# A change to a kernel

A Trainium2 kernel in Tile. Each change is traced through the code before it is run; then its result is given, and at the end why.

## The inputs

From the reference program:

~~~python
D_MODEL = 1024
BATCH = 1
SEQ = 512
DEPTH = 2
HEAD_DIM = 64
HG_W = D_MODEL // 4
HG_HEADS = HG_W // HEAD_DIM
NSA_W = D_MODEL // 2
NSA_HEADS = NSA_W // HEAD_DIM
NSA_GQA = 4
NSA_KV_HEADS = NSA_HEADS // NSA_GQA
KV_W = NSA_KV_HEADS * HEAD_DIM
GM_W = D_MODEL - HG_W - NSA_W
GM_HEADS = GM_W // HEAD_DIM
D_MIX = HG_W + NSA_W + GM_W
IN_COLS = 4 * HG_W + NSA_W + 6 * KV_W + 3 * NSA_HEADS + 2 * GM_W
D_FF = 4 * D_MODEL
ROPE_THETA = 10000.0
HGRN_CHUNK = 64
CMP_LEN = 32
CMP_STRIDE = 16
CMP_HIDDEN = 256
SLC_BLOCK = 64
SLC_TOPN = 16
WINDOW = 512
Q_BLOCK = 128
GMLP_CHUNK = 128
DN_ALPHA = (2 * DEPTH) ** 0.25
DN_BETA = (8 * DEPTH) ** -0.25
NEG = -1e30
BIG = 1e30
F_MIN = 1e-30
kernel_name = 'hymba_style_hgrn2_nsa_gmlp_deepnorm_adaln'
_first_inputs = setup_inputs
_narrow_inputs = setup_inputs
~~~

The reference program's inputs, by name, type and shape:

~~~text
x: float32 [1, 512, 1024]
c: float32 [1, 1024]
positions: int32 [1, 512]
w_in: float32 [2, 1024, 2840]
w_o: float32 [2, 1024, 1024]
hgrn_lower_bounds: float32 [2, 256]
hgrn_norm_w: float32 [2, 64]
cmp_pe_k: float32 [2, 32, 64]
cmp_w1_k: float32 [2, 2048, 256]
cmp_w2_k: float32 [2, 256, 64]
cmp_pe_v: float32 [2, 32, 64]
cmp_w1_v: float32 [2, 2048, 256]
cmp_w2_v: float32 [2, 256, 64]
gmlp_norm_w: float32 [2, 256]
gmlp_norm_b: float32 [2, 256]
gmlp_w_s: float32 [2, 4, 128, 128]
gmlp_b_s: float32 [2, 4, 128]
w_ff1: float32 [2, 1024, 4096]
w_ff2: float32 [2, 4096, 1024]
w_ada: float32 [2, 1024, 6144]
b_ada: float32 [2, 6144]
ln1_w: float32 [2, 1024]
ln1_b: float32 [2, 1024]
ln2_w: float32 [2, 1024]
ln2_b: float32 [2, 1024]
~~~

## The kernel

This version passes the check below. Parts that the changes do not touch are left out, as marked.

~~~python
import bisect
import heapq
import math
from contextlib import ExitStack
import numpy as np
import concourse.bass as bass
import concourse.tile as tile
from concourse import mybir
from concourse._compat import with_exitstack
F32 = mybir.dt.float32
R32 = mybir.dt.float32r
BF = mybir.dt.bfloat16
I32 = mybir.dt.int32
U8 = mybir.dt.uint8
AF = mybir.ActivationFunctionType
OP = mybir.AluOpType
AX = mybir.AxisListType
S = 512
D = 1024
L = 2
NT = S // 128
KD = D // 128
INC = 2840
DFF = 4096
HD = 64
ALPHA = float((2 * L) ** 0.25)
NEG = -1e30
C_HQ, C_HI, C_NQ, C_KC, C_KW, C_GU = 0, 512, 1024, 1536, 2048, 2328
NBLK = 31
BOOST = 700
# ... lines 31 to 65 left out
class VT:
    def __init__(self, cls, shape, dt, name, base=None, lim=None):
        self.res = [x for x in (cls, lim) if x is not None]
        self.q = {}
        self.cls, self.shape, self.dt, self.name, self.base = cls, tuple(shape), dt, name, base
        self.writers, self.readers = [], []
        self.left = 0
        self.slot = self.slot_ap = None
        self.order = None
        self.bank_end, self.bank_eng = 0.0, None
        self.last_end = 0.0
    def view(self):
        n = int(np.prod(self.shape[1:]))
        return VA(self, 0, self.shape[0], np.arange(n).reshape(self.shape[1:]), self.dt, ())
class VA:
    __slots__ = ("vt", "p0", "p1", "idx", "dt", "chain")
    def __init__(self, vt, p0, p1, idx, dt, chain):
        self.vt, self.p0, self.p1, self.idx, self.dt, self.chain = vt, p0, p1, idx, dt, chain
    @property
    def shape(self):
        return (self.p1 - self.p0,) + self.idx.shape
    def __getitem__(self, key):
        if not isinstance(key, tuple):
            key = (key,)
        s = key[0]
        a, b, st = s.indices(self.p1 - self.p0)
        assert st == 1
        idx = self.idx[key[1:]] if len(key) > 1 else self.idx
        if not isinstance(idx, np.ndarray):
            idx = np.asarray(idx)
        return VA(self.vt, self.p0 + a, self.p0 + b, idx, self.dt, self.chain + (("get", key),))
    def rearrange(self, pattern, **sizes):
        return VA(self.vt, self.p0, self.p1, _np_rearrange(self.idx, pattern, sizes), self.dt,
                  self.chain + (("re", pattern, sizes),))
    def to_broadcast(self, shape):
        return VA(self.vt, self.p0, self.p1, np.broadcast_to(self.idx, shape[1:]), self.dt,
                  self.chain + (("bc", list(shape)),))
    def bitcast(self, dt):
        return VA(self.vt, self.p0, self.p1, self.idx, dt, self.chain + (("cast", dt),))
    def region(self):
        f = self.idx
        if f.size == 0:
            return (self.p0, self.p1, 0, 0)
        first = f[(0,) * f.ndim]
        last = f[(-1,) * f.ndim]
        return (self.p0, self.p1, int(first), int(last) + 1)
    def real(self):
        vt = self.vt
        ap = vt.slot_ap
        for c in self.chain:
            if c[0] == "get":
                ap = ap[c[1]]
            elif c[0] == "re":
                ap = ap.rearrange(c[1], **c[2])
            elif c[0] == "bc":
                ap = ap.to_broadcast(c[1])
            else:
                ap = ap.bitcast(c[1])
        return ap
def _overlap(a, b):
    return a[0] < b[1] and b[0] < a[1] and a[2] < b[3] and b[2] < a[3]
class Op:
    __slots__ = ("ahead", "alts", "port", "deps", "eng_no", "place", "prio", "seq", "reads", "writes", "succ", "nd", "ready", "vts", "newv", "eng", "end",
                 "tabs", "banks", "done")
ALT_WAIT = 500.0
AHEAD = dict(adaq=1e9, wraw=1e9, adaw=400, x0=1e9, rows=1e9, posi=1e9)
AHEAD_ELSE = 200
NFILL = 1
OPEN_V, OPEN_G = 69.0, 147.0
WAIT = 62.0
ROUNDS = 6
LAT = {"PE": dict(PE=0.0, V=200.0, A=200.0, G=200.0, SP=200.0),
       "V": dict(PE=200.0, V=115.0, A=130.0, G=160.0, SP=150.0),
       "A": dict(PE=230.0, V=145.0, A=130.0, G=170.0, SP=150.0),
       "G": dict(PE=200.0, V=70.0, A=70.0, G=70.0, SP=100.0),
       "SP": dict(PE=100.0, V=0.0, A=0.0, G=0.0, SP=0.0)}
STEPS = (1, 1, 2, 2, 2)
F0SHIFT = 0
HSHIFT = -300
RSHIFT = -100
NAM = 4
PSW = 600
HAM = 4096 / 1.2
WBOOST = 400
WBOOSTH = 0
TABLES = {"Exp": (0, 6, 22), "Tanh": (0, 2, 8, 10, 11, 12, 18, 19, 20), "Sigmoid": (2, 21), "Ln": (5, 6),
          "Silu": (18,), "Sin": (9, 18, 19)}
class Eng:
    def __init__(self, plan, name):
        self.plan, self.name = plan, name
    def __getattr__(self, method):
        def f(*a, **k):
            return self.plan.op([(self.name, method, a, k)])
        return f
class Plan:
    def __init__(self, nc, static_tile, psum_classes):
        self.nc, self.static_tile = nc, static_tile
        self.ops = []
        self.classes = {}
        self.psum = set(psum_classes)
        self.shift = 0.0
        self.lims = {}
        self.PE, self.V, self.A, self.G, self.SP = (Eng(self, n) for n in ("PE", "V", "A", "G", "SP"))
        self.handles = {"PE": nc.tensor, "V": nc.vector, "A": nc.scalar, "G": nc.gpsimd, "SP": nc.sync}
    def add_class(self, name, n, width, pool):
        self.classes[name] = dict(free=[(0.0, i) for i in range(n)], pool=pool, width=width, queue=[], n=n)
    def tile(self, cls, shape, dt, name, lim=None):
        assert cls in self.classes, cls
        return VT(cls, shape, dt, name, lim=lim if lim is not None else self.lims.get(name)).view()
    def limit(self, name, n):
        self.add_class("#" + name, n, 0, None)
        self.lims[name] = "#" + name
    def static(self, ap, shape, dt, name):
        v = VT(None, shape, dt, name)
        v.slot_ap = ap
        return v.view()
    def cost(self, eng, method, a, k):
        vas = [x for x in list(a) + list(k.values()) if isinstance(x, VA)]
        out = k.get("out", a[0] if a else None)
        n = max(int(v.idx.size) for v in vas)
        ps = [v.vt.cls in self.psum for v in vas]
        if eng == "PE":
            if method == "transpose":
                return (a[1].p1 - a[1].p0) / 1.2 + 2.5
            n = max(int(a[2].idx.size), 32)
            if a[2].dt == F32:
# ... lines 192 to 223 left out
    def shares(self, eng, method, a, k):
        if eng == "G":
            return method not in ("memset", "iota")
        if eng != "V" or method == "memset":
            return False
        out = k.get("out", a[0] if a else None)
        ins = [x for x in list(a[1:]) + [x for n, x in k.items() if n != "out"] if isinstance(x, VA)]
        ins = [v for v in ins if v.vt.cls not in self.psum and (v.idx.size > 1 or out.idx.size == 1)]
        if method in ("tensor_copy", "tensor_scalar"):
            return bool(ins) and out.vt.cls not in self.psum
        return len(ins) > 1
    def op(self, alts, also=()):
# ... lines 236 to 287 left out
        for vt in o.vts:
# ... lines 289 to 305 left out
        return o
    def schedule(self, rounds=ROUNDS):
        keep = [(o, o.nd) for o in self.ops]
        tiles = {vt: vt.left for o in self.ops for vt in o.vts}
        free = {n: list(c["free"]) for n, c in self.classes.items()}
        best = None
        def reset():
            for o, nd in keep:
                o.nd, o.ready, o.done = nd, 0.0, False
            for vt, n in tiles.items():
                vt.left, vt.slot, vt.q = n, None, {}
                vt.bank_end, vt.bank_eng, vt.last_end = 0.0, None, 0.0
            for n, c in self.classes.items():
                c["free"] = list(free[n])
# ... lines 320 to 327 left out
        for vt, slot in best[2]:
# ... lines 329 to 364 left out
    def shift_need(need, lo, hi, by):
        need[lo:hi] = [n + by for n in need[lo:hi]]
    def place_all(self):
        T = {e: 0.0 for e in ("PE", "V", "A", "G", "SP")}
# ... lines 369 to 400 left out
        INF = float("inf")
        def push(o):
            for i, alt in enumerate(o.alts):
                heapq.heappush(pend[alt[0]], (o.ready, o.seq, i, o))
# ... lines 405 to 435 left out
        def bank_time(o, e):
            return max([vt.bank_end for vt in o.banks if vt.bank_eng != e], default=0.0)
        def port_time(o, ai, e):
            if e not in port or not o.port[ai]:
                return 0.0
            return port["G"] - OPEN_V if e == "V" else port["V"] - OPEN_G
# ... lines 442 to 597 left out
    def place(self, vt):
        pool, width = self.classes[vt.cls]["pool"], self.classes[vt.cls]["width"]
        n = int(np.prod(vt.shape[1:]))
        t = pool.tile([128, width], vt.dt, name="%s_%d" % (vt.name, vt.slot), tag="%s%d" % (vt.cls, vt.slot))
        ap = t[:vt.shape[0], :n]
        if len(vt.shape) > 2:
            names = ["d%d" % i for i in range(len(vt.shape) - 1)]
            ap = ap.rearrange("p (%s) -> p %s" % (" ".join(names), " ".join(names)),
                              **dict(zip(names, vt.shape[1:])))
        vt.slot_ap = ap
    def emit(self, order):
        for o, ai in order:
            e, method, a, k = o.alts[ai]
            for vt in o.vts:
                if vt.slot_ap is None:
                    self.place(vt)
            a = [x.real() if isinstance(x, VA) else x for x in a]
            k = {n: (x.real() if isinstance(x, VA) else x) for n, x in k.items()}
            getattr(self.handles[e], method)(*a, **k)
@with_exitstack
def trunk(ctx: ExitStack, tc: tile.TileContext, I, out, depth=L):
    nc = tc.nc
    x, c, positions = I["x"], I["c"], I["positions"]
    def dram(t, off, ap):
        return bass.AP(tensor=t.tensor, offset=t.offset + off, ap=ap)
    cp = ctx.enter_context(tc.tile_pool(name="sb", bufs=1))
    pp = ctx.enter_context(tc.tile_pool(name="psum", bufs=1, space=bass.MemoryType.PSUM))
    dp = ctx.enter_context(tc.tile_pool(name="scratch", bufs=1, space=bass.MemoryType.DRAM))
    plan = Plan(nc, None, ("ps",))
    V, A, G, PE, SP = plan.V, plan.A, plan.G, plan.PE, plan.SP
    NRAW, NT2 = 6, 80
    def slots(cls, n, width, pool=cp):
        plan.add_class(cls, n, width, pool)
    slots("t2", NT2, 512)
# ... lines 632 to 636 left out
    def big(shape=(128, 512), dt=F32, name="t2"):
        return plan.tile("t2", shape, dt, name)
    def pair(dt=R32, name="pair"):
        return big(dt=dt, name=name), big(dt=dt, name=name)
    def small(shape, name, bufs, dt=F32):
        if name not in plan.classes:
            slots(name, bufs, int(np.prod(shape[1:])))
        return plan.tile(name, shape, dt, name)
    def static(shape, dt, name):
        return plan.static(cp.tile(list(shape), dt, name=name), shape, dt, name)
    def ps(shape=(128, 512), dt=F32, name="ps"):
        return plan.tile("ps", shape, dt, name)
    def acc_bank(tag="acc"):
        return plan.tile("ps", (128, 512), F32, "acc")
    ident = static([128, 128], F32, "ident")
    G.memset(ident, 0.0)
    G.affine_select(ident, ident, pattern=[[-1, 128]], compare_op=OP.not_equal, fill=1.0, base=0, channel_multiplier=1)
    identb = static([128, 128], BF, "identb")
    V.tensor_copy(identb, ident)
    ones = static([128, 128], F32, "ones")
# ... lines 657 to 673 left out
    bada = bcol.rearrange("p (l v k) -> p l v k", l=2, v=6)
# ... lines 675 to 683 left out
    G.affine_select(mtmp, zeros, pattern=[[-1, 128]], compare_op=OP.is_ge, fill=NEG, base=0, channel_multiplier=1)
# ... lines 685 to 691 left out
    cvalid = static([128, 1], F32, "cvalid")
# ... lines 693 to 697 left out
    G.iota(ti, pattern=[[1, 128]], base=0, channel_multiplier=0)
    si = static([128, 1], I32, "si")
    G.iota(si, pattern=[[1, 1]], base=0, channel_multiplier=1)
# ... lines 701 to 706 left out
        V.tensor_scalar(tsh, ti, lv, None, op0=OP.logical_shift_right)
# ... lines 708 to 728 left out
    MAGIC = 12582912.0
    TWO_PI = 2.0 * math.pi
# ... lines 731 to 733 left out
    PI_S = 3.1415925
    for shift, dst in ((0.0, sin2), (0.25, cos2)):
        V.tensor_scalar(kk, ang, 1.0 / TWO_PI, shift, op0=OP.mult, op1=OP.add)
        V.tensor_scalar(kk, kk, MAGIC, None, op0=OP.add)
# ... lines 738 to 759 left out
    V.tensor_scalar(bsh, bsc, 0.5, None, op0=OP.mult)
# ... lines 761 to 774 left out
    G.memset(mhalf, -0.5)
    def rsqrt(dst, src, scale, eps):
        n = src.shape[1]
        G.tensor_scalar(dst, src, scale, eps, op0=OP.mult, op1=OP.add)
        G.tensor_tensor(dst, dst, mhalf[:, :n], op=OP.pow)
    def scale_rows(t, c1):
        plan.op([("G", "tensor_scalar", (t, t, c1, 1.0), dict(op0=OP.mult, op1=OP.mult)),
                 ("V", "tensor_scalar", (t, t, c1, None), dict(op0=OP.mult)),
                 ("A", "activation", (t, t, AF.Copy), dict(scale=c1))])
    def vg(method, *a):
        plan.op([("V", method, a, {}), ("G", method, a, {})])
    def gv(method, *a):
        plan.op([("G", method, a, {}), ("V", method, a, {})])
    def copy(dst, src):
        plan.op([("A", "activation", (dst, src, AF.Copy), {}), ("V", "tensor_copy", (dst, src), {})])
    def split(dst_hi, dst_lo, src, pool=False):
        copy(dst_hi, src)
        hi = dst_hi.bitcast(F32)
        alts = [("V", "tensor_sub", (dst_lo, src, hi), {})]
        if pool:
            alts.append(("G", "tensor_sub", (dst_lo, src, hi), {}))
        plan.op(alts)
    def wunit(w, off, rowlen, ncols=512, nk=2, held=""):
        raw = plan.tile("raw", (128, 2, 512), F32, "wraw")
        SP.dma_start(raw[:, :nk, :ncols], dram(w, off, [[rowlen, 128], [128 * rowlen, nk], [1, ncols]]))
        out = []
        keep, plan.shift = plan.shift, plan.shift - (WBOOSTH if held else WBOOST)
        for k in range(nk):
            hi, lo = big((128, 512), R32, "whi" + held), big((128, 512), R32, "wlo" + held)
            split(hi[:, :ncols], lo[:, :ncols], raw[:, k, :ncols], True)
            out.append((hi, lo))
        plan.shift = keep
        return out
    def mm3(o, lh, ll, rh, rl, start, stop, **kw):
        PE.matmul(o, lh, rh, start=start, stop=False, **kw)
        PE.matmul(o, lh, rl, start=False, stop=False, **kw)
        PE.matmul(o, ll, rh, start=False, stop=stop, **kw)
    def k_steps(n, steps):
        u = 0
        for nk in steps or (2,) * (n // 2):
            yield u, nk
            u += nk
    def tok_steps(xT, w, off, rowlen, ncols, kt, evac, steps=None):
        n = len(kt)
        per = 1 if ncols > 256 else 2
        banks = [acc_bank() for _ in range(NT // per)]
        out = [banks[j // per][:, j % per * 256:j % per * 256 + ncols] for j in range(NT)]
        kw = dict(skip_group_check=True) if per > 1 else {}
        for u, nk in k_steps(n, steps):
            wk = wunit(w, off + u * 128 * rowlen, rowlen, ncols, nk)
            for j in range(NT):
                for k in range(nk):
                    t = xT[kt[u + k]]
                    mm3(out[j], t[0][:, j * 128:(j + 1) * 128], t[1][:, j * 128:(j + 1) * 128],
                        wk[k][0][:, :ncols], wk[k][1][:, :ncols], u + k == 0 and j % per == 0, u + k == n - 1, **kw)
                if u + nk == n and j % per == per - 1:
                    for jj in range(j - per + 1, j + 1):
                        evac(jj, out[jj])
            yield
# ... lines 834 to 846 left out
    def tok_serial(xT, w, off, rowlen, kt, evac, rows=None, parts=None):
# ... lines 848 to 851 left out
        for j in range(NT):
            if parts and j == NT - 1:
                for c0, c1, ev in parts:
                    b = acc_bank()[:, :c1 - c0]
                    for k in range(n):
                        t = xT[kt[k]]
                        mm3(b, t[0][:, j * 128:], t[1][:, j * 128:], wk[k][0][:, c0:c1], wk[k][1][:, c0:c1],
                            k == 0, k == n - 1)
                    ev(c0, c1, b)
                break
            b = acc_bank()
# ... lines 863 to 867 left out
    def col_halves(xT, w, off, rowlen, kt, evac, first):
        banks = [acc_bank() for _ in range(4)]
        wk = []
        kw = dict(skip_group_check=True)
        for u in range(0, first, 2):
            wk += wunit(w, off + u * 128 * rowlen, rowlen)
        for th in range(2):
            ts = slice(th * 256, th * 256 + 256)
            for k in range(first):
                for j in range(4):
                    t = xT[kt[k]]
                    mm3(banks[j][:, ts], wk[k][0][:, j * 128:(j + 1) * 128], wk[k][1][:, j * 128:(j + 1) * 128],
                        t[0][:, ts], t[1][:, ts], k == 0 and th == 0, False, **kw)
        for u in range(first, KD, 2):
            wk = wunit(w, off + u * 128 * rowlen, rowlen)
            for j in range(4):
                for k in range(2):
                    t = xT[kt[u + k]]
                    mm3(banks[j], wk[k][0][:, j * 128:(j + 1) * 128], wk[k][1][:, j * 128:(j + 1) * 128],
                        t[0], t[1], False, u + k == KD - 1, **kw)
                if u == KD - 2:
                    evac(j, banks[j])
    def run(*gens):
        gens = list(gens)
        while gens:
            for g in list(gens):
                if next(g, "end") == "end":
                    gens.remove(g)
    def tok_group(*a):
        run(tok_steps(*a))
    def col_group(*a):
        run(col_steps(*a))
    def bcast_row(t, off, n, tl):
        SP.dma_start(tl, dram(t, off, [[0, 128], [1, n]]))
    def ada_accs(l, parts, c0, n):
        accs = [big(name="adacc")[:, :n] for _ in parts]
        nk = max(512 // n, 2)
        for u in range(0, KD, nk):
            for (v, eng), acc in zip(parts, accs):
                raw = plan.tile("raw", (128, 2, 512), F32, "adaw") if n == 512 else big((128, nk, n), name="adaq")
                SP.dma_start(raw, dram(I["w_ada"], l * D * 6 * D + u * 128 * 6 * D + v * D + c0,
                                       [[6 * D, 128], [128 * 6 * D, nk], [1, n]]))
                for k in range(u, u + nk):
                    s_ = silc[:, k:k + 1]
                    w = raw[:, k - u]
                    t = acc if k == 0 or eng == "V" else big(name="adat")[:, :n]
                    if eng == "A":
                        A.activation(t, w, AF.Copy, scale=s_)
                    elif eng == "G":
                        G.tensor_scalar(t, w, s_, 1.0, op0=OP.mult, op1=OP.mult)
                    elif k == 0:
                        V.tensor_scalar(acc, w, s_, None, op0=OP.mult)
                    else:
                        V.scalar_tensor_tensor(acc, w, s_, acc, op0=OP.mult, op1=OP.add)
                    if k and eng != "V":
                        G.tensor_add(acc, acc, t)
        return accs
    def ada_cols(l, v, c0, acc, dst):
        nb = acc.shape[1] // 128
        p = ps()[:, :nb * 128]
        for b in range(nb):
            PE.transpose(p[:, b * 128:(b + 1) * 128], acc[:, b * 128:(b + 1) * 128], ident)
        t = small([128, 4], "adat4", 4)[:, :nb]
        V.tensor_reduce(t, p.rearrange("p (b k) -> p b k", k=128), axis=AX.X, op=OP.add)
        V.tensor_add(dst, t, bada[:, l, v, c0 // 128:c0 // 128 + nb])
    def ada_row(l, v, eng="V"):
        gs = []
        for half in range(2):
            g = big(name="grow")
            bcast_row(I["b_ada"], l * 6 * D + v * D + half * 512, 512, g)
            acc, = ada_accs(l, [(v, eng)], half * 512, 512)
            p = ps()
            if eng == "V":
                hi, lo = pair(name="adas")
                split(hi, lo, acc, True)
                PE.matmul(p, onesr, hi, start=True, stop=False)
                PE.matmul(p, onesr, lo, start=False, stop=True)
            else:
                PE.matmul(p, ones, acc, start=True, stop=True)
            V.scalar_tensor_tensor(g, p, 1.0, g, op0=OP.add, op1=OP.add)
            gs.append(g)
            yield gs
    def ada_scale_shift(l, vsh, vsc, lw, lbias, steps=(4, 4), engs=("V", "V")):
        sb = small([128, 2, 8], "adasb", 3)
        yield sb
        for b, nb in k_steps(KD, steps):
            h = slice(b, b + nb)
            accs = ada_accs(l, [(vsh, engs[0]), (vsc, engs[1])], b * 128, nb * 128)
            if lw is None:
                for m, bias in ((1, bada1), (0, bada[:, l, vsh, :])):
                    p = ps()[:, :nb]
                    for i in range(nb):
                        PE.matmul(p[:, i:i + 1], accs[m][:, i * 128:(i + 1) * 128], ones[:, 0:1], start=True, stop=True)
                    V.tensor_add(sb[:, 1 - m, h], p, bias[:, h])
                yield sb
                continue
            tmp = small([128, 2, 4], "adatmp", 2)[:, :, :nb]
            for m, v in enumerate((vsh, vsc)):
                ada_cols(l, v, b * 128, accs[m], tmp[:, m])
            V.scalar_tensor_tensor(sb[:, 0, h], tmp[:, 1], 1.0, lw[:, h], op0=OP.add, op1=OP.mult)
            V.scalar_tensor_tensor(sb[:, 1, h], tmp[:, 1], 1.0, lbias[:, h], op0=OP.add, op1=OP.mult)
            V.tensor_add(sb[:, 1, h], sb[:, 1, h], tmp[:, 0])
            yield sb
    def affine_cols(f, p, sb, k):
        sc, sh = sb[:, 0, k:k + 1], sb[:, 1, k:k + 1]
        plan.op([("A", "activation", (f, p, AF.Identity), dict(bias=sh, scale=sc)),
                 ("V", "tensor_scalar", (f, p, sc, sh), dict(op0=OP.mult, op1=OP.add))])
    def hT_tile(p, sb, k):
        t = pair(name="hT")
        f = big(name="hf32")
        affine_cols(t[0], p, sb, k)
        affine_cols(f, p, sb, k)
        hi = t[0].bitcast(F32)
        plan.op([("V", "tensor_sub", (t[1], f, hi), {}), ("G", "tensor_sub", (t[1], f, hi), {})])
        return t
    def make_hT(yn, sb):
        hT = [pair(name="hT") for _ in range(KD)]
        keep = plan.shift
        for th in range(2):
            plan.shift = keep + (HSHIFT if th == 0 else 0)
            ts = slice(th * 256, th * 256 + 256)
            for k in range(KD):
                p = ps()[:, :256]
                for j in (1, 0):
                    PE.transpose(p[:, j * 128:(j + 1) * 128], yn[2 * th + j][k // 4][:, (k % 4) * 128:(k % 4 + 1) * 128],
                                 ident)
                f = big((128, 256), name="hf32")
                affine_cols(f, p, sb, k)
                plan.op([("V", "tensor_copy", (hT[k][0][:, ts], f), {}),
                         ("A", "activation", (hT[k][0][:, ts], f, AF.Copy), {})])
# ... lines 998 to 1000 left out
    def layer_norm_rows(r, stats):
        mv = small([128, 4], "lnmv", 4)
        V.bn_aggr(mv[:, 0:2], stats)
        rsqrt(mv[:, 2:3], mv[:, 1:2], 1.0, 1e-5)
        for h in range(2):
            V.tensor_scalar(r[h], r[h], mv[:, 0:1], mv[:, 2:3], op0=OP.subtract, op1=OP.mult)
    def rope(src, nh, j, dst, dup=False):
        s3 = src.rearrange("p (h d) -> p h d", d=64)
        if dup:
# ... lines 1010 to 1023 left out
    def layer(l, yn, xd, sb1, rest, mods):
# ... lines 1025 to 1048 left out
        def ev_hqf(j, p):
            if j < 2:
                th = big(name="act512")
                A.activation(th, p, AF.Tanh, scale=0.5)
                V.scalar_tensor_tensor(hgq[j], th, 1.0, p, op0=OP.add, op1=OP.mult)
            else:
                A.activation(hgs[j - 2], p, AF.Sigmoid)
                A.activation(hgk[j - 2], p, AF.Sigmoid, scale=-1.0)
# ... lines 1057 to 1085 left out
        def more():
            plan.shift = RSHIFT
            next(rest, None)
            plan.shift = 0
        fq, fk = hgq, hgk
        F_MIN = 1e-30
# ... lines 1092 to 1161 left out
        def beside(steps, every):
            for n, _ in enumerate(steps):
                if n % every == every - 1:
                    next(rec, None)
# ... lines 1166 to 1170 left out
        more()
        KhS = small([128, 2, 544], "KhS", 1, R32)
        KlS = small([128, 2, 544], "KlS", 1, R32)
        KhW = [big(dt=R32, name="KhW") for _ in range(2)]
        KlW = [big(dt=R32, name="KlW") for _ in range(2)]
        Vt = [big((128, 2, 2, 128), R32, name="Vt") for _ in range(NT)]
        KV2 = [[big(name="KV2") for _ in range(2)] for _ in range(2)]
        def keys(j, kind, kr):
# ... lines 1179 to 1182 left out
            if kind == 0:
                sl = slice(32 + 128 * j, 160 + 128 * j)
                A.activation(KhS[:, :, sl], src, AF.Copy)
                V.tensor_sub(KlS[:, :, sl], src, KhS[:, :, sl].bitcast(F32))
            else:
                sl = slice(128 * j, 128 + 128 * j)
                for g in range(2):
                    A.activation(KhW[g][:, sl], src[:, g], AF.Copy)
                    V.tensor_sub(KlW[g][:, sl], src[:, g], KhW[g][:, sl].bitcast(F32))
        def values(j, kind, src):
            s3 = src.rearrange("p (g d) -> p g d", g=2)
            A.activation(Vt[j][:, kind, :, 0:64], s3, AF.Copy)
            V.tensor_sub(Vt[j][:, kind, :, 64:128], s3, Vt[j][:, kind, :, 0:64].bitcast(F32))
# ... lines 1196 to 1204 left out
                PE.transpose(p2[:, m * 128:(m + 1) * 128], kr[m], ident)
            for m in range(2):
                for g in range(2):
                    src = p2[g * 64:(g + 1) * 64, m * 128:(m + 1) * 128]
                    A.activation(KV2[m][g][0:64, 128 * j:128 * j + 128], src, AF.Copy)
                    s0 = 1 if j == 0 else 0
                    A.activation(KV2[m][g][64:128, 128 * j + s0 - 1:128 * j + 127], src[:, s0:], AF.Copy)
        beside(tok_steps(hT, w_in, win0 + C_KC, INC, 512, kt, ev_kv), 2)
        more()
        gates = small([128, NT, 24], "gates", 2)
        def ev_kw(j, p):
            kr = big((128, 256), name="krope")
            rope(p[:, 0:128], 2, j, kr, dup=True)
            values(j, 1, p[:, 128:256])
            A.activation(gates[:, j], p[:, 256:280], AF.Tanh, scale=0.5)
            V.tensor_scalar(gates[:, j], gates[:, j], 0.5, 0.5, op0=OP.mult, op1=OP.add)
            keys(j, 1, kr)
        beside(tok_steps(hT, w_in, win0 + C_KW, INC, 280, kt, ev_kw), 2)
        run(rec)
        vc = [None, None]
        def gelu2(dst, src, n, tag):
            a = big(name="gel")
            npart = src.shape[0]
            a = a[:npart, :n]
            A.activation(a, src, AF.Square)
            V.tensor_scalar(a, a, 0.044715, 1.0, op0=OP.mult, op1=OP.add)
            (V.tensor_mul if src.vt.cls == "ps" else lambda *z: vg("tensor_mul", *z))(a, a, src)
            A.activation(a, a, AF.Tanh, scale=math.sqrt(2.0 / math.pi))
            V.scalar_tensor_tensor(dst, a, 1.0, src, op0=OP.add, op1=OP.mult)
        pe_cols = small([128, 2, 16], "pecol", 2)
        per = big((16, 2, 128), name="perow")
        for m, nm in enumerate(("cmp_pe_k", "cmp_pe_v")):
            SP.dma_start(per[:, m, :], dram(I[nm], l * 32 * 64, [[128, 16], [1, 128]]))
        pp_ = ps()
        for m in range(2):
            PE.transpose(pp_[:, 16 * m:16 * m + 16], per[:, m, :], ident[:16, :16])
        V.tensor_copy(pe_cols.rearrange("p a b -> p (a b)"), pp_[:, :32])
        for m, (n1, n2) in enumerate((("cmp_w1_k", "cmp_w2_k"), ("cmp_w1_v", "cmp_w2_v"))):
            w2 = big((128, 2, 2, 64), name="cw2")
            for r in range(2 - m):
                SP.dma_start(w2[:, :, r, :], dram(I[n2], l * 256 * 64, [[64, 128], [128 * 64, 2], [1, 64]]))
            ph = ps()
            for q4 in range(4):
                w1 = plan.tile("raw", (128, 4, 256), F32, "cw1")
                SP.dma_start(w1, dram(I[n1], l * 2048 * 256 + q4 * 512 * 256,
                                           [[256, 128], [128 * 256, 4], [1, 256]]))
                blk = big((128, 4, 2, NBLK), name="cblk")
                for g in range(2):
                    kv = KV2[m][g].rearrange("p (n r) -> p r n", r=16)
                    pec = pe_cols[:, m, 4 * q4:4 * q4 + 4].rearrange("p (r o) -> p r o", o=1).to_broadcast([128, 4, NBLK])
                    a0 = (8 * q4) % 16
                    n0 = (8 * q4) // 16
                    vg("tensor_add", blk[:, :, g, :], kv[:, a0:a0 + 7:2, n0:n0 + NBLK], pec)
                for r in range(4):
                    lp = 4 * q4 + r
# ... lines 1260 to 1262 left out
            gelu2(hid, ph[:62, :256], 256, "")
            pt = ps()
            for hh in range(2):
                PE.transpose(pt[:, hh * 62:hh * 62 + 62], hid[:, hh * 128:(hh + 1) * 128], ident[:62, :62])
            hidT = big((128, 2, 62), name="chidT")
            A.activation(hidT.rearrange("p a b -> p (a b)"), pt[:, :124], AF.Copy)
            po = ps()
            if m == 0:
                for hh in range(2):
                    PE.matmul(po[:, :62], w2[:, hh].rearrange("p r d -> p (r d)"), hidT[:, hh],
                              start=hh == 0, stop=hh == 1)
                src = po[:, :62].rearrange("p (g n) -> p g n", g=2)
                A.activation(KhS[:, :, 0:31], src, AF.Copy, scale=0.5)
                A.activation(KhS[:, :, 31:32], zero2, AF.Copy)
                V.scalar_tensor_tensor(KlS[:, :, 0:31], src, 0.5, KhS[:, :, 0:31].bitcast(F32), op0=OP.mult,
                                       op1=OP.subtract)
                V.tensor_copy(KlS[:, :, 31:32], zero2)
            else:
                for g in range(2):
                    vc[g] = big((128, 128), R32, name="vc")
                    G.memset(vc[g].bitcast(F32), 0.0)
                    for hh in range(2):
                        PE.matmul(po[:31, g * 64:(g + 1) * 64], hidT[:, hh, g * 31:(g + 1) * 31], w2[:, hh, 0, :],
                                  start=hh == 0, stop=hh == 1)
                for g in range(2):
                    src = po[:31, g * 64:(g + 1) * 64]
                    for h in range(4):
                        r_ = slice(32 * h, 32 * h + 31)
                        A.activation(vc[g][r_, 0:64], src, AF.Copy, scale=0.5)
                        V.scalar_tensor_tensor(vc[g][r_, 64:128], src, 0.5, vc[g][r_, 0:64].bitcast(F32),
                                               op0=OP.mult, op1=OP.subtract)
        hv_ = [big((128, 2, 256), name="hv") for _ in range(2)]
        hgg_ = [big((128, 2, 256), name="hgg") for _ in range(2)]
# ... lines 1296 to 1300 left out
        V.tensor_scalar(nwh, nwt, 0.5, None, op0=OP.mult)
        def ev_hi(j, p):
            A.activation(hv[j], p, AF.Copy, scale=0.5)
        def ev_hg(j, p):
            th = big((128, 256), name="act256")
            A.activation(th, p, AF.Tanh, scale=0.5)
            V.scalar_tensor_tensor(hgg[j], th, 1.0, p, op0=OP.add, op1=OP.mult)
            g3 = hgg[j].rearrange("p (h d) -> p h d", h=4)
            vg("tensor_mul", g3, g3, nwh[:, None, :].to_broadcast([128, 4, 64]))
        gmu = [big((128, NT, 128), name="gmu") for _ in range(2)]
        gmv = [big((128, NT, 128), name="gmv") for _ in range(2)]
        gnw = big((128, 2, 256), name="gnw")
        bcast_row(I["gmlp_norm_w"], l * 256, 256, gnw[:, 0])
        bcast_row(I["gmlp_norm_b"], l * 256, 256, gnw[:, 1])
        def ev_gu(j, p):
            gx = big((128, 256), name="gx")
            A.activation(gx, p, AF.Copy)
            ge = big((128, 256), name="ge")
            gelu2(ge, gx, 256, "")
            for k in range(2):
                copy(gmu[k][:, j], ge[:, k * 128:(k + 1) * 128])
        def ev_gv(j, p):
            gx = big((128, 256), name="gx")
            A.activation(gx, p, AF.Copy)
            ge = big((128, 256), name="ge")
            gelu2(ge, gx, 256, "")
            st = small([128, 6], "gst", 2)
            V.bn_stats(st, ge)
            mv = small([128, 4], "gmv4", 2)
            V.bn_aggr(mv[:, 0:2], st)
            rsqrt(mv[:, 2:3], mv[:, 1:2], 1.0, 4e-5)
            V.tensor_scalar(ge, ge, mv[:, 0:1], mv[:, 2:3], op0=OP.subtract, op1=OP.mult)
            vg("tensor_mul", ge, ge, gnw[:, 0])
            for k in range(2):
                vg("tensor_add", gmv[k][:, j], ge[:, k * 128:(k + 1) * 128], gnw[:, 1, k * 128:(k + 1) * 128])
        def fillers():
            for c0, ev in ((C_HI, ev_hi), (C_HI + 256, ev_hg), (C_GU + 256, ev_gv), (C_GU, ev_gu)):
                yield from tok_steps(hT, w_in, win0 + c0, INC, 256, kt, ev)
        filler = fillers()
        mixT = [None] * KD
        for k in range(2, 6):
            mixT[k] = pair(name="mixT")
        def att_unit(g, i):
            n = 128 * (i + 1)
            Ps = []
            Pc = small([128, 4, 32], "Pc", 4)
            nm = small([128, 4, 3], "amax", NAM)
            sm = small([128, 4, 3], "asum", NAM)
            for h in range(4):
                q = qs[g, i][:, h, :]
                dg = 32 + 128 * i
                p0 = ps(name="aps")
                if i < 3:
                    lo0, n0 = 0, 32 + n
                else:
                    lo0, n0 = 32, n
                Pt = (big(name="P0"), big(name="P1"))
                need = Pt + (Pc, nm, sm)
                plan.op([("PE", "matmul", (p0[:, :n0], q, KhS[:, g, lo0:32 + n]), dict(start=True, stop=False))],
                        also=need)
                PE.matmul(p0[:, :n0], q, KlS[:, g, lo0:32 + n], start=False, stop=False)
                PE.matmul(p0[:, n0 - 128:n0], identb, mneg, start=False, stop=i == 3)
                if i < 3:
                    PE.matmul(p0[:, 0:32], identb, cneg[:, i, :], start=False, stop=True)
                    pcm = p0[:, 0:32]
                else:
                    p2 = ps(name="aps")
                    pcm = p2[:, 0:32]
                    plan.op([("PE", "matmul", (pcm, q, KhS[:, g, 0:32]), dict(start=True, stop=False))], also=need)
                    PE.matmul(pcm, q, KlS[:, g, 0:32], start=False, stop=False)
                    PE.matmul(pcm, identb, cneg[:, i, :], start=False, stop=True)
                p1 = ps(name="aps")
                plan.op([("PE", "matmul", (p1[:, :n], q, KhW[g][:, :n]), dict(start=True, stop=False))], also=need)
                PE.matmul(p1[:, :n], q, KlW[g][:, :n], start=False, stop=False)
                PE.matmul(p1[:, n - 128:n], identb, mneg, start=False, stop=True)
                srcs = (p0[:, n0 - n:n0], p1[:, :n], pcm)
                for m in range(3):
                    V.tensor_reduce(nm[:, h, m:m + 1], srcs[m], axis=AX.X, op=OP.max, negate=True)
                dsts = (Pt[0][:, :n], Pt[1][:, :n], Pc[:, h])
                for m in range(3):
                    A.activation(dsts[m], srcs[m], AF.Exp, bias=nm[:, h, m:m + 1],
                                 accum_out=sm[:, h, m:m + 1])
                Ps.append(Pt)
            cf = small([128, 4, 3], "acoef", 4)
            V.reciprocal(cf, sm)
            gt = gates[:, i, 12 * g:12 * g + 12].rearrange("p (h m) -> p h m", m=3)
            V.tensor_mul(cf[:, :, 0:1], cf[:, :, 0:1], gt[:, :, 1:2])
            V.tensor_mul(cf[:, :, 1:2], cf[:, :, 1:2], gt[:, :, 2:3])
            V.tensor_mul(cf[:, :, 2:3], cf[:, :, 2:3], gt[:, :, 0:1])
            if i == 0:
                V.tensor_scalar(cf[:, :, 2:3], cf[:, :, 2:3], cvalid, None, op0=OP.mult)
            for h in range(4):
                for m in range(2):
                    scale_rows(Ps[h][m][:, :n], cf[:, h, m:m + 1])
            gv("tensor_mul", Pc, Pc, cf[:, :, 2:3].to_broadcast([128, 4, 32]))
            po = ps(name="aps")
            for kt_ in range(i + 1):
                for m in range(2):
                    pt = ps(name="aps")
                    for h in range(4):
                        PE.transpose(pt[:, h * 128:(h + 1) * 128], Ps[h][m][:, kt_ * 128:(kt_ + 1) * 128], ident)
                    th, tl = pair(name="PT")
                    split(th, tl, pt)
                    lhs = Vt[kt_][:, m, g, :]
                    PE.matmul(po, lhs, th, start=kt_ + m == 0, stop=False, skip_group_check=True)
                    PE.matmul(po, lhs, tl, start=False, stop=False, skip_group_check=True)
            pt = ps(name="aps")[:, :128]
            PE.transpose(pt, Pc.rearrange("p h n -> p (h n)"), ident)
            th, tl = pcT[g]
            for h in range(4):
                r_, c_ = slice(32 * h, 32 * h + 32), slice(128 * h, 128 * h + 128)
                split(th[r_, c_], tl[r_, c_], pt[r_])
            PE.matmul(po, vc[g], th, start=False, stop=False, skip_group_check=True)
            PE.matmul(po, vc[g], tl, start=False, stop=True, skip_group_check=True)
            o32 = big((128, 2, 128), name="o32")
            pv = po.rearrange("p (a b t) -> p a b t", a=2, b=2)
            A.activation(o32[0:64], pv[64:128, :, 0, :], AF.Copy)
            A.activation(o32[64:128], pv[64:128, :, 1, :], AF.Copy)
            V.tensor_add(o32[0:64], pv[0:64, :, 0, :], o32[0:64])
            V.tensor_add(o32[64:128], pv[0:64, :, 1, :], o32[64:128])
            for a in range(2):
                t = mixT[2 + 2 * g + a]
                split(t[0][:, i * 128:(i + 1) * 128], t[1][:, i * 128:(i + 1) * 128], o32[:, a, :], True)
        pcT = [pair(name="pcT") for _ in range(2)]
        for t in pcT[0] + pcT[1]:
            G.memset(t.bitcast(F32), 0.0)
        for i in range(NT):
            for g in range(2):
                att_unit(g, i)
                if g:
                    more()
                for _ in range(NFILL):
                    next(filler, None)
        run(filler)
        qe, ke = fq, fk
        for k in range(2):
            mixT[k] = pair(name="mixT")
        st_t = [small([128, 2, 128], "hst", 2) for _ in range(2)]
        for t in st_t:
            G.memset(t, 0.0)
        pts = [ps(), ps()]
        for ch in range(NT):
            sl = slice(ch * 128, (ch + 1) * 128)
            po = ps()
            if ch:
                for pr in range(2):
                    PE.matmul(po[:, pr * 128:(pr + 1) * 128], qe[pr][:, sl], st_t[ch % 2][:, pr, :],
                              start=pr == 0, stop=False, skip_group_check=True)
            for h in range(4):
                PE.matmul(po[:, h * 64:(h + 1) * 64], atts[ch][:, h, :],
                          hv[ch][:, h * 64:(h + 1) * 64], start=ch == 0 and h == 0, stop=h == 3,
                          skip_group_check=True)
            if ch < NT - 1:
                pk = ps()
# ... lines 1455 to 1463 left out
                for pr in range(2):
                    for hh in range(2):
                        r_ = slice(hh * 64, hh * 64 + 64)
                        src = pst[r_, pr * 128 + hh * 64:pr * 128 + hh * 64 + 64]
                        if ch == 0:
                            V.tensor_copy(stn[r_, pr, r_], src)
                        else:
                            V.scalar_tensor_tensor(stn[r_, pr, r_], sprev[r_, pr, r_], fts[pr][7][r_, ch:ch + 1],
                                                   src, op0=OP.mult, op1=OP.add)
            sq = big((128, 256), name="hsq")
            A.activation(sq, po[:, :256], AF.Square)
            ms = small([128, 4], "hms", 2)
            V.tensor_reduce(ms, sq.rearrange("p (h d) -> p h d", h=4), axis=AX.X, op=OP.add)
            rsqrt(ms, ms, 1.0 / 64.0, 1e-6)
            og = big((128, 256), name="hog")
            V.tensor_mul(og.rearrange("p (h d) -> p h d", h=4), po[:, :256].rearrange("p (h d) -> p h d", h=4),
                         ms.rearrange("p (h o) -> p h o", o=1).to_broadcast([128, 4, 64]))
            vg("tensor_mul", og, og, hgg[ch])
            for pr in range(2):
                PE.transpose(pts[pr][:, sl], og[:, pr * 128:(pr + 1) * 128], ident)
        for pr in range(2):
            split(mixT[pr][0], mixT[pr][1], pts[pr])
        wsr = big((128, 4, 128), name="wsr")
        SP.dma_start(wsr, dram(I["gmlp_w_s"], l * 4 * 128 * 128, [[128, 128], [128 * 128, 4], [1, 128]]))
        G.affine_select(wsr, wsr, pattern=[[0, 4], [-1, 128]], compare_op=OP.is_ge, fill=0.0, base=0,
                        channel_multiplier=1)
# ... lines 1490 to 1518 left out
        def ev_o(half):
            def ev(j, p):
                t = big(name="rt")
                V.tensor_mul(t, p, mods["g1"][half])
                residual(xd, j, half, r[j][half], t, sts[j])
                if half:
                    layer_norm_rows(r[j], sts[j])
            return ev
# ... lines 1527 to 1537 left out
        return r
    def residual(xd, j, half, dst, t, st):
        xr = big(name="xr")
        SP.dma_start(xr, xrows(xd, j, half))
        V.scalar_tensor_tensor(dst, xr, ALPHA, t, op0=OP.mult, op1=OP.add)
        n = st.shape[1] // 2
        for i in range(n):
            w = 512 // n
            V.bn_stats(st[:, half * n + i, :], dst[:, i * w:(i + 1) * w])
    def affine_rows(r, wname, bname, l, xd, E):
        for half in range(2):
            wt, bt = big(name="lnw"), big(name="lnb")
            bcast_row(I[wname], l * D + half * 512, 512, wt)
            bcast_row(I[bname], l * D + half * 512, 512, bt)
            for j in range(NT):
                t = big(name="xs")
                E.tensor_mul(t, r[j][half], wt)
                E.tensor_add(t, t, bt)
                SP.dma_start(xrows(xd, j, half), t)
    def ff(l, xd, r, mods, ahead):
# ... lines 1558 to 1560 left out
        def ff1(fg):
            def ev(j, p):
                a = big(name="ffa")
                A.activation(a, p, AF.Relu)
                t = pair(name="aT")
                s32 = big(name="ffs")
                A.activation(t[0], a, AF.Square)
                V.tensor_mul(s32, a, a)
                V.tensor_sub(t[1], s32, t[0].bitcast(F32))
                aT[4 * fg + j] = t
# ... lines 1571 to 1597 left out
                        if half:
                            layer_norm_rows(y[j], sts[j])
                off = l * DFF * D + f0 * 128 * D + half * 512
                if gi == 3 and half and final:
                    final_half(off, list(range(f0, f0 + 8)))
                elif gi == 3 and half:
                    tok_serial(aT, I["w_ff2"], off, D, list(range(f0, f0 + 8)), ev)
                else:
                    tok_group(aT, I["w_ff2"], off, D, 512, list(range(f0, f0 + 8)), ev)
        final = l == depth - 1
        lw = []
        bases = []
        def final_base(j):
            base = big(name="base")
            vg("tensor_mul", base, y[j][1], mods["g2"][1])
            xr = big(name="xr")
            SP.dma_start(xr, xrows(xd, j, 1))
            V.scalar_tensor_tensor(base, xr, ALPHA, base, op0=OP.mult, op1=OP.add)
            bases.append(base)
        def final_rows(j, c0, c1, p):
            d = y[j]
            c = slice(c0, c1)
            t = big(name="rt")[:, c]
            V.tensor_mul(t, p, mods["g2"][1][:, c])
            vg("tensor_add", d[1][:, c], t, bases[j][:, c])
            n = sts[j].shape[1] // 2
            V.bn_stats(sts[j][:, n + c0 // 256, :], d[1][:, c])
            if c1 < 512:
                return
            mv = small([128, 4], "lnmv", 4)
            V.bn_aggr(mv[:, 0:2], sts[j])
            rsqrt(mv[:, 2:3], mv[:, 1:2], 1.0, 1e-5)
            if j < NT - 2:
                pieces = ((1, 0, 512, G), (0, 0, 512, V))
            elif j < NT - 1:
                pieces = ((0, 0, 512, V), (1, 0, 512, V))
            else:
                pieces = ((1, 320, 512, G), (0, 0, 512, V), (1, 0, 320, V))
            if pieces[0][3] is G:
                V.tensor_scalar(mv[:, 3:4], mv[:, 0:1], -1.0, None, op0=OP.mult)
            for half, a, b, E in pieces:
                c = slice(a, b)
                w, bias = lw[half]
                t = big(name="xs")[:, c]
                if E is G:
                    A.activation(t, d[half][:, c], AF.Identity, bias=mv[:, 3:4])
                    G.tensor_mul(t, t, w[:, c])
                    A.activation(t, t, AF.Copy, scale=mv[:, 2:3])
                    G.tensor_add(t, t, bias[:, c])
                else:
                    V.scalar_tensor_tensor(t, d[half][:, c], mv[:, 0:1], w[:, c], op0=OP.subtract, op1=OP.mult)
                    V.scalar_tensor_tensor(t, t, mv[:, 2:3], bias[:, c], op0=OP.mult, op1=OP.add)
                SP.dma_start(dram(out, j * 128 * D + half * 512 + a, [[D, 128], [1, b - a]]), t)
        def final_half(off, kt):
            for half in range(2):
                wt, bt = big(name="lnw"), big(name="lnb")
                bcast_row(I["ln2_w"], l * D + half * 512, 512, wt)
                bcast_row(I["ln2_b"], l * D + half * 512, 512, bt)
                lw.append((wt, bt))
            for j in range(NT):
                final_base(j)
            ev = lambda c0, c1, p: final_rows(NT - 1, c0, c1, p)
            tok_serial(aT, I["w_ff2"], off, D, kt, lambda j, p: final_rows(j, 0, 512, p), None,
                       [(0, 256, ev), (256, 512, ev)])
        for gi in range(4):
# ... lines 1663 to 1671 left out
        for _ in ahead:
            pass
        return y
    def scratch(n):
        return plan.static(dp.tile([S, D], F32, name="xd%d" % n), (S, D), F32, "xd%d" % n)
    def xrows(t, j, half):
        if isinstance(t, VA):
            return t[j * 128:(j + 1) * 128, half * 512:(half + 1) * 512]
        return dram(t, j * 128 * D + half * 512, [[D, 128], [1, 512]])
# ... lines 1681 to 1684 left out
    for l in range(depth):
        def rest(m, dst, eng="V"):
            for gs in ada_row(m, 2, eng):
                yield
            dst["g1"] = gs
            for sb2 in ada_scale_shift(m, 3, 4, lnc[:, 0, m, :], lnc[:, 1, m, :], (4, 4), (eng, eng)):
                yield
            dst["sb2"] = sb2
# ... lines 1693 to 1698 left out
        def ahead():
            for gs in ada_row(l, 5):
                yield
            cur["g2"] = gs
            if l == depth - 1:
                return
            for nxt["sb"] in ada_scale_shift(l + 1, 0, 1, lnc[:, 2, l, :], lnc[:, 3, l, :]):
                yield
            yield from rest(l + 1, nxt)
# ... lines 1708 to 1717 left out
_INS = ['x', 'c', 'positions', 'w_in', 'w_o', 'hgrn_lower_bounds', 'hgrn_norm_w', 'cmp_pe_k', 'cmp_w1_k',
        'cmp_w2_k', 'cmp_pe_v', 'cmp_w1_v', 'cmp_w2_v', 'gmlp_norm_w', 'gmlp_norm_b', 'gmlp_w_s', 'gmlp_b_s',
        'w_ff1', 'w_ff2', 'w_ada', 'b_ada', 'ln1_w', 'ln1_b', 'ln2_w', 'ln2_b']
_OUT = (1, S, D)
def kernel(**inputs):
# ... lines 1723 to 1729 left out
    for name in _INS:
        a = _np.ascontiguousarray(inputs[name])
        arrays[f"in_{name}_dram"] = a
        args[name] = nc.dram_tensor(f"in_{name}_dram", a.shape, _mybir.dt.from_np(a.dtype),
                                    kind="ExternalInput").ap()
    out = nc.dram_tensor("out_0_dram", _OUT, F32, kind="ExternalOutput").ap()
# ... lines 1736 to 1740 left out
~~~

## The check

Each version is built for the chip and then run in the instruction-level simulator with its race detector on. The run must end, and the outputs must be finite and agree with the reference within bounds. A version can fail by a data race, a semaphore race, a deadlock, NaN or inf, wrong values, a read of memory that it has not written, or a refusal by the build. The simulator fills memory that was never written with NaN and refuses most reads of bytes that still belong to an earlier tile. Tile gives a tile its slot at its first write; tiles of one tag take their slots in the order in which the code first writes them, while other ready work may be reordered; a deadlock over slots is found when the kernel is built. The race detector takes semaphore waits and drains, with what follows from them, as order. Queue order serves between TensorE's matmuls and transposes, except in the row-tile case below; on another engine it does not order a compute instruction's write after an earlier compute instruction's read, whatever the distance. It also counts as data races, when nothing orders them, two engines on one PSUM bank and 32-partition quadrant, reads included; two matmuls from different row tiles of one tiling mode into one bank and quadrant; and two Pool instructions in which different Q7 cores both read or both write the same 16 partitions, the cores being counted from each operand's start partition. A wait on an engine's compute instruction covers its earlier compute instructions. Most reads of SBUF or PSUM bytes last written under another tensor's name are refused, padding included.

## Change 1, to the kernel above

~~~diff
--- before.py
+++ after.py
@@ -133,7 +133,7 @@
 NFILL = 1
 OPEN_V, OPEN_G = 69.0, 147.0
 WAIT = 62.0
-ROUNDS = 6
+ROUNDS = 1
 LAT = {"PE": dict(PE=0.0, V=200.0, A=200.0, G=200.0, SP=200.0),
        "V": dict(PE=200.0, V=115.0, A=130.0, G=160.0, SP=150.0),
        "A": dict(PE=230.0, V=145.0, A=130.0, G=170.0, SP=150.0),
@@ -1373,26 +1373,24 @@
                 plan.op([("PE", "matmul", (p1[:, :n], q, KhW[g][:, :n]), dict(start=True, stop=False))], also=need)
                 PE.matmul(p1[:, :n], q, KlW[g][:, :n], start=False, stop=False)
                 PE.matmul(p1[:, n - 128:n], identb, mneg, start=False, stop=True)
-                srcs = (p0[:, n0 - n:n0], p1[:, :n], pcm)
+                srcs = (pcm, p0[:, n0 - n:n0], p1[:, :n])
                 for m in range(3):
                     V.tensor_reduce(nm[:, h, m:m + 1], srcs[m], axis=AX.X, op=OP.max, negate=True)
-                dsts = (Pt[0][:, :n], Pt[1][:, :n], Pc[:, h])
+                dsts = (Pc[:, h], Pt[0][:, :n], Pt[1][:, :n])
                 for m in range(3):
                     A.activation(dsts[m], srcs[m], AF.Exp, bias=nm[:, h, m:m + 1],
                                  accum_out=sm[:, h, m:m + 1])
                 Ps.append(Pt)
             cf = small([128, 4, 3], "acoef", 4)
+            gt = gates[:, i, 12 * g:12 * g + 12].rearrange("p (h m) -> p h m", m=3)
             V.reciprocal(cf, sm)
-            gt = gates[:, i, 12 * g:12 * g + 12].rearrange("p (h m) -> p h m", m=3)
-            V.tensor_mul(cf[:, :, 0:1], cf[:, :, 0:1], gt[:, :, 1:2])
-            V.tensor_mul(cf[:, :, 1:2], cf[:, :, 1:2], gt[:, :, 2:3])
-            V.tensor_mul(cf[:, :, 2:3], cf[:, :, 2:3], gt[:, :, 0:1])
+            V.tensor_mul(cf, cf, gt)
             if i == 0:
-                V.tensor_scalar(cf[:, :, 2:3], cf[:, :, 2:3], cvalid, None, op0=OP.mult)
+                V.tensor_scalar(cf[:, :, 0:1], cf[:, :, 0:1], cvalid, None, op0=OP.mult)
             for h in range(4):
                 for m in range(2):
-                    scale_rows(Ps[h][m][:, :n], cf[:, h, m:m + 1])
-            gv("tensor_mul", Pc, Pc, cf[:, :, 2:3].to_broadcast([128, 4, 32]))
+                    scale_rows(Ps[h][m][:, :n], cf[:, h, m + 1:m + 2])
+            gv("tensor_mul", Pc, Pc, cf[:, :, 0:1].to_broadcast([128, 4, 32]))
             po = ps(name="aps")
             for kt_ in range(i + 1):
                 for m in range(2):
@@ -1406,12 +1404,13 @@
                     PE.matmul(po, lhs, tl, start=False, stop=False, skip_group_check=True)
             pt = ps(name="aps")[:, :128]
             PE.transpose(pt, Pc.rearrange("p h n -> p (h n)"), ident)
-            th, tl = pcT[g]
+            tc_ = big((128, 2, 128), R32, name="pcT")
+            th, tl = tc_[:, 0], tc_[:, 1]
+            split(th, tl, pt)
             for h in range(4):
                 r_, c_ = slice(32 * h, 32 * h + 32), slice(128 * h, 128 * h + 128)
-                split(th[r_, c_], tl[r_, c_], pt[r_])
-            PE.matmul(po, vc[g], th, start=False, stop=False, skip_group_check=True)
-            PE.matmul(po, vc[g], tl, start=False, stop=True, skip_group_check=True)
+                PE.matmul(po[:, c_], vc[g][r_], th[r_], start=False, stop=False, skip_group_check=True)
+                PE.matmul(po[:, c_], vc[g][r_], tl[r_], start=False, stop=h == 3, skip_group_check=True)
             o32 = big((128, 2, 128), name="o32")
             pv = po.rearrange("p (a b t) -> p a b t", a=2, b=2)
             A.activation(o32[0:64], pv[64:128, :, 0, :], AF.Copy)
@@ -1421,9 +1420,6 @@
             for a in range(2):
                 t = mixT[2 + 2 * g + a]
                 split(t[0][:, i * 128:(i + 1) * 128], t[1][:, i * 128:(i + 1) * 128], o32[:, a, :], True)
-        pcT = [pair(name="pcT") for _ in range(2)]
-        for t in pcT[0] + pcT[1]:
-            G.memset(t.bitcast(F32), 0.0)
         for i in range(NT):
             for g in range(2):
                 att_unit(g, i)
~~~

### Trace

1. The diff, hunk by hunk.
 - `ROUNDS = 1`: a constant used as the default of `schedule`; no buffer named.
 - `srcs`, `dsts` in `att_unit`: order becomes (pcm, p0, p1) and (Pc, P0, P1); touches columns of `nm` and `sm`.
 - `acoef`: three gate multiplies become `V.tensor_mul(cf, cf, gt)`; `cvalid` moves to column 0; `scale_rows` reads column `m + 1`; `Pc` is scaled by column 0.
 - `pcT`: a per-unit tile `tc_` of (128, 2, 128) R32 in class `t2` replaces `th, tl = pcT[g]`; one `split` of the whole `pt` replaces four block splits; two K=128 matmuls become eight matmuls on `[r_]` slices into `po[:, c_]`.
 - The four `pcT` tiles and their `G.memset` are removed.

2. `ROUNDS`. Does one round still leave a schedule? `best = None`, then `reset`, then `for vt, slot in best[2]`. The loop body lies in omitted lines of `schedule`, so only the call's shape is visible. A count of one plausibly still fills `best`; no fault follows from a printed line.

3. Column order in `nm` and `sm`. With m=0 the reduce reads `pcm` and writes `nm[:, h, 0:1]`. The Exp with m=0 reads the same `pcm`, the same `nm` column, writes `Pc[:, h]` (32 wide, matching pcm) and `sm[:, h, 0:1]`. With m=1, `p0[:, n0 - n:n0]` goes to `Pt[0][:, :n]`; with m=2, `p1[:, :n]` goes to `Pt[1][:, :n]`. Widths at i=0: 32, 128, 128; at i=3: 32, 512, 512, with pcm in its own tile p2. All twelve columns of `sm` are written over h=0..3 before `V.reciprocal(cf, sm)`.

4. Gates. The old code multiplied slot 0 (p0) by gate 1, slot 1 (p1) by gate 2 and slot 2 (compressed) by gate 0. The new slots are compressed=0, p0=1, p1=2, so `cf * gt` elementwise gives compressed×gate 0, p0×gate 1, p1×gate 2. Both operands are [128, 4, 3]: `gt` rearranges twelve columns as (h, 3). The `cvalid` scale at i=0 reaches column 0, the compressed branch. `cf[:, h, m + 1:m + 2]` gives 1 for P0 and 2 for P1. `Pc` takes column 0 broadcast to 32. The values agree with the earlier form.

5. The new tile. Does `tc_` fit, and is it written before its reads? 2 × 128 = 256 elements against `t2` width 512. `split(th, tl, pt)` has `copy` write all of `th` (128 partitions × 128), then V writes all of `tl` from `pt` minus `th`. Row 32h+n of `pt` is the transpose of Pc's column (h, n), and all 32 entries per head were written by Exp. So every byte of `tc_` read by the matmuls is written under its own name; the removed memset is no longer needed, since no off-diagonal block exists.

6. Is anything off in the contraction's shape? For h=1, `r_` = 32:64 and `c_` = 128:256. The stationary is `vc[g][32:64]`, [32, 128]; the moving is `th[32:64]`, [32, 128]; the output is `po[:, 128:256]`, 128 partitions × 128 columns. Row 63 of `vc[g]` is zero from its memset, since only 31 rows per head are filled. Head h of the old block-diagonal product gave exactly this. Starts 0, 32, 64, 96 are those the Trainium skill's TensorE page names for row tiles. `start=False` throughout: the first matmul into `po` at `kt_ + m == 0` covered all 512 columns, so the bits are set and these add. Numerically the sum is right if the writes land one after another.

7. Do they? Where does each of the eight matmuls write? `po` is one [128, 512] F32 PSUM tile: 2 KiB per partition, one bank. Each writes 128 partitions, so all four quadrants of that bank. The row tile follows the operands' start partition with K=32:
 - h=0: rows 0–31, columns 0–127, bank of po, quadrants 0–3;
 - h=1: rows 32–63, columns 128–255, same bank, quadrants 0–3;
 - h=2: rows 64–95, columns 256–383, same;
 - h=3: rows 96–127, columns 384–511, same.
 Columns are disjoint, but a different address in the same bank and quadrant still collides. The PSUM page of the Trainium skill states that different row tiles may not access one bank at the same time, and that two TensorE writes of this kind into one bank and quadrant raise the collision error, with wrong sums at small widths. The old matmuls on `vc[g]` and `th` had K=128 and spanned all rows, so this question did not arise for them.

8. Does anything order h=0's second matmul before h=1's first? The candidates are these.
 - Queue order on PE: the check excludes it across row tiles.
 - The data waits: both read `tc_`, whose writers are the `split` ops on A or V. Those wait on the transpose into `pt`, which precedes all eight; a wait on them says nothing of an earlier member of the eight.
 - Output tracking: Tile serializes same-bank pairs of two engines, while two TensorE instructions get queue order only, with row tiles the stated exception.
 - Reader in between: `po` is first read by `A.activation(o32[0:64], pv[64:128, :, 0, :], AF.Copy)`, after all eight.
 So the pair has no semaphore wait between its two members. A chance wait of an interleaved PE instruction on another engine that in turn waited on h=0's matmul could order one pair. The printed code forces none for any of the three row-tile changes in each of the eight units per layer.

9. Might the tiling modes differ, and so escape? All eight have K=32 and M=128, hence one mode. The preceding `PE.matmul(po, lhs, th, ...)` have K=128 and cover every row group, so they are not the concern.

10. The remaining places. The removed memsets carried no wait needed elsewhere: `pcT` was used only in `att_unit`. Slots in `t2` shrink by four long-lived tiles and gain a short-lived one per unit; `tc_` is taken after the unit's P tiles and released after eight matmuls. Slot decisions sit partly in omitted lines; no cycle follows from printed ones. `split` with `pool` unset uses A or V on PSUM, legal for both, never Pool.

11. Weighing: the gate reorder, the new tile and the arithmetic hold. The fault is the four row tiles writing one bank and the same quadrants with only queue order between them, and it occurs at the first attention unit, i=0, g=0, at the step from h=0 to h=1. The forecast is that the race detector reports a data race there, ahead of any comparison of values.

Verdict before the run: it fails with a data race (chance of passing: 5 in 100).

### Result

The version failed with a data race.

~~~text
PsumBankConflict: PSUM bank conflict (core 0): PE WRITE(aps_3_2475) and the earlier PE WRITE(aps_3_2475) both use PSUM bank 3, partitions 0-31, and nothing orders them: the earlier instruction is PE instruction #854 and engine PE is only synchronized with PE instructions through #832. PSUM collision: two Tensor Engine matmuls from different row tiles (stationary operands at SBUF partitions 0 and 32, tiling mode 32x128) write the same PSUM bank quadrant (partitions 0-127 and 0-127) without ordering. The PE array runs different row tiles of one tiling mode concurrently; on trn2 this is NRT error 1004 (PSUM_COLLISION) at 4 or more fp32 columns per matmul and silently wrong sums at 1-2 columns.
Prior Instruction I-2483 :  PE Matmult wait:S[DVE_49]>=418 out=[dt.float32@aps_3_2475_set:[[512, 128], [1, 128]]] in=[dt.float32r@pcT_79_2455_set+128:[[512, 32], [1, 128]], dt.float32r@vc_59_1883_set:[[512, 32], [1, 128]]] start_tensor_calc=False stop_tensor_calc=False tile_size=(32, 128) tile_position=(0, 0) 
Current Instruction I-2484 :  PE Matmult out=[dt.float32@aps_3_2475_set+128:[[512, 128], [1, 128]]] in=[dt.float32r@pcT_79_2455_set+16384:[[512, 32], [1, 128]], dt.float32r@vc_59_1883_set+16384:[[512, 32], [1, 128]]] start_tensor_calc=False stop_tensor_calc=False tile_size=(32, 128) tile_position=(32, 0) 
~~~

## Trying a fix

Steps 7 and 8 found it: #854 is h=0's matmul with `tl`, I-2484 is h=1's with `th`. Their K=32 operands start at partitions 0 and 32, and both write bank 3 of `aps_3_2475`. PE is synchronized only through #832. K=128 matmuls remove the row tiles.

~~~diff
--- before.py
+++ after.py
@@ -1280,5 +1280,5 @@
             else:
                 for g in range(2):
-                    vc[g] = big((128, 128), R32, name="vc")
+                    vc[g] = big((128, 4, 128), R32, name="vc")
                     G.memset(vc[g].bitcast(F32), 0.0)
                     for hh in range(2):
@@ -1289,6 +1289,6 @@
                     for h in range(4):
                         r_ = slice(32 * h, 32 * h + 31)
-                        A.activation(vc[g][r_, 0:64], src, AF.Copy, scale=0.5)
-                        V.scalar_tensor_tensor(vc[g][r_, 64:128], src, 0.5, vc[g][r_, 0:64].bitcast(F32),
+                        A.activation(vc[g][r_, h, 0:64], src, AF.Copy, scale=0.5)
+                        V.scalar_tensor_tensor(vc[g][r_, h, 64:128], src, 0.5, vc[g][r_, h, 0:64].bitcast(F32),
                                                op0=OP.mult, op1=OP.subtract)
         hv_ = [big((128, 2, 256), name="hv") for _ in range(2)]
@@ -1409,7 +1409,7 @@
             split(th, tl, pt)
             for h in range(4):
-                r_, c_ = slice(32 * h, 32 * h + 32), slice(128 * h, 128 * h + 128)
-                PE.matmul(po[:, c_], vc[g][r_], th[r_], start=False, stop=False, skip_group_check=True)
-                PE.matmul(po[:, c_], vc[g][r_], tl[r_], start=False, stop=h == 3, skip_group_check=True)
+                c_ = slice(128 * h, 128 * h + 128)
+                PE.matmul(po[:, c_], vc[g][:, h], th, start=False, stop=False, skip_group_check=True)
+                PE.matmul(po[:, c_], vc[g][:, h], tl, start=False, stop=h == 3, skip_group_check=True)
             o32 = big((128, 2, 128), name="o32")
             pv = po.rearrange("p (a b t) -> p a b t", a=2, b=2)
~~~

All eight matmuls now span every row, so queue order serves. Block h of `vc` is zero outside head h's rows, and `th` and `tl` are fully written and finite, so the other heads add zero. The tile takes 512 elements, the full `t2` width, and no extra slot. The existing memset covers all four blocks. What remains is the altered schedule with `ROUNDS = 1`, whose later part the first run never reached; that risk looks small. Chance of passing: 88 in 100.

The patched version passed the check.

The pass confirms that eight K=128 matmuls on a block-diagonal `vc` need no order beyond the queue; the patched version was not run on a chip. The patch cures the fault and keeps the single `split`, the per-unit `tc_` and the gate reorder. It gives up the K=32 contraction: three quarters of each stationary block are zeros, and the `G.memset` of each `vc` covers four times the elements.

## Why change 1 failed

The PSUM page of the Trainium skill decides the case: two TensorE writes from different row tiles of one tiling mode into one bank and quadrant collide unless something orders them. Before the change, `PE.matmul(po, vc[g], th, ...)` contracted all 128 partitions, so no second row tile existed and queue order was enough. A chip would be harmed: that page measures error 1004 at four or more fp32 columns per matmul, and these write 128.

The trace in hindsight. Steps 7 and 8 decided it, and they hold. Step 11 named the change from h=0 to h=1, and the message shows that pair. Its "at the first attention unit, i=0, g=0" is likely, since the message prints no unit.

Steps 2 and 10 lean on omitted `schedule` and slot lines. The failing version built and reached simulation, and the patched version passed with `ROUNDS = 1` and the per-unit tile in place, which settles both doubts for it.

To carry over. When matmuls take operand slices that put them in different row tiles of one tiling mode, check whether they write the same PSUM bank and quadrant with no order between them; disjoint columns and TensorE queue order do not separate them.
